# A change to a kernel

A Trainium2 kernel in raw Bass. Each change is traced through the code before it is run; then its result is given, and at the end why.

## The inputs

From the reference program:

~~~python
D_MODEL = 1024
BATCH = 1
SEQ = 256
DEPTH = 2
CTX_LEN = 256
GRID_W = 64
D_MIX = D_MODEL
DIFF_HEADS = 4
DIFF_HEAD_DIM = 32
DIFF_V_DIM = 2 * DIFF_HEAD_DIM
DIFF_WIDTH = DIFF_HEADS * DIFF_V_DIM
HGRN_HEADS = 4
HGRN_K = 128
HGRN_V = 128
HGRN_WIDTH = HGRN_HEADS * HGRN_V
HGRN_CHUNK = 32
SWA_Q_HEADS = 4
SWA_KV_HEADS = 2
SWA_GROUP = SWA_Q_HEADS // SWA_KV_HEADS
SWA_HEAD_DIM = 64
SWA_WIDTH = SWA_Q_HEADS * SWA_HEAD_DIM
WINDOW = 128
Q_BLOCK = 128
D_FF = 2816
N_EXPERTS = 8
TOP_K = 2
ROPE_BASE = 10000.0
NORM_EPS = 1e-6
IN_SIZES = (DIFF_WIDTH,) * 3 + (HGRN_WIDTH,) * 5 + (SWA_WIDTH, SWA_KV_HEADS * SWA_HEAD_DIM, SWA_KV_HEADS * SWA_HEAD_DIM)
D_IN = sum(IN_SIZES)
N_DENSE = (DEPTH + 1) // 2
N_MOE = DEPTH // 2
F32 = jnp.float32
kernel_name = 'hymba_style_diffusion_hybrid_trunk'
_drawn_inputs = setup_inputs
def setup_inputs(seed: int = 0) -> dict:
    key = jax.random.key(seed)
    ks = jax.random.split(key, 24)
    nrm = lambda k, shape, s: jax.random.normal(k, shape, F32) * s
    gain = lambda k, shape: 1.0 + 0.02 * jax.random.normal(k, shape, F32)
    return {
        'x': nrm(ks[0], (BATCH, SEQ, D_MODEL), 1.0),
        'c': nrm(ks[1], (BATCH, D_MODEL), 1.0),
        'ctx': nrm(ks[2], (BATCH, CTX_LEN, D_MODEL), 1.0),
        'c_ctx': nrm(ks[3], (D_MODEL,), 1.0),
        'ada_w': nrm(ks[4], (DEPTH, D_MODEL, 6 * D_MODEL), 0.5 * D_MODEL ** -0.5),
        'ada_b': nrm(ks[5], (DEPTH, 6 * D_MODEL), 0.02),
        'norm_mix_g': gain(ks[6], (DEPTH, D_MODEL)),
        'norm_ffn_g': gain(ks[7], (DEPTH, D_MODEL)),
        'w_in': nrm(ks[8], (DEPTH, D_MODEL, D_IN), D_MODEL ** -0.5),
        'w_out': nrm(ks[9], (DEPTH, D_MIX, D_MODEL), D_MIX ** -0.5),
        'diff_qk_norm_g': gain(ks[10], (DEPTH, 2, DIFF_HEAD_DIM)),
        'diff_lambda': nrm(ks[11], (DEPTH, 4, DIFF_HEAD_DIM), 0.1),
        'diff_subln_g': gain(ks[12], (DEPTH, DIFF_V_DIM)),
        'hgrn_lb_logits': nrm(ks[13], (2, DEPTH, HGRN_WIDTH), 0.5),
        'hgrn_norm_g': gain(ks[14], (DEPTH, HGRN_V)),
        'swa_qk_norm_g': gain(ks[15], (DEPTH, 2, SWA_HEAD_DIM)),
        'swa_sink': nrm(ks[16], (DEPTH, SWA_Q_HEADS), 0.5),
        'ffn_w1': nrm(ks[17], (N_DENSE, D_MODEL, D_FF), D_MODEL ** -0.5),
        'ffn_w3': nrm(ks[18], (N_DENSE, D_MODEL, D_FF), D_MODEL ** -0.5),
        'ffn_w2': nrm(ks[19], (N_DENSE, D_FF, D_MODEL), D_FF ** -0.5),
        'moe_router': nrm(ks[20], (N_MOE, D_MODEL, N_EXPERTS), D_MODEL ** -0.5),
        'moe_w1': nrm(ks[21], (N_MOE, N_EXPERTS, D_MODEL, D_FF), D_MODEL ** -0.5),
        'moe_w3': nrm(ks[22], (N_MOE, N_EXPERTS, D_MODEL, D_FF), D_MODEL ** -0.5),
        'moe_w2': nrm(ks[23], (N_MOE, N_EXPERTS, D_FF, D_MODEL), D_FF ** -0.5),
    }
def setup_inputs(seed=0):
    import zlib
    import numpy as np
    out = dict(_drawn_inputs(seed))
    spreads = {}
    factors = {'norm_mix_g': 6.389,
     'norm_ffn_g': 3.872,
     'diff_qk_norm_g': 8.0,
     'diff_lambda': 2.712,
     'diff_subln_g': 50.52,
     'hgrn_lb_logits': 8.0,
     'hgrn_norm_g': 6.904,
     'swa_qk_norm_g': 8.0,
     'swa_sink': 8.0}
    for name, (base, spread) in spreads.items():
        noise = np.random.default_rng([zlib.crc32(name.encode()), seed]).standard_normal(out[name].shape)
        drawn = base * np.exp(spread * noise) if base else spread * noise
        out[name] = jnp.asarray(drawn.astype(out[name].dtype))
    for name, factor in factors.items():
        out[name] = (out[name] * factor).astype(out[name].dtype)
    return out
~~~

## The kernel

This version passes the check below. Parts that the changes do not touch are left out, as marked.

~~~python
from contextlib import ExitStack
import math
import numpy as np
import concourse.bass as bass
import concourse.mybir as mybir
F32 = mybir.dt.float32
U8 = mybir.dt.uint8
BF16 = mybir.dt.bfloat16
I32 = mybir.dt.int32
ALU = mybir.AluOpType
ACT = mybir.ActivationFunctionType
AX = mybir.AxisListType
P = 128
D = 1024
KC = D // P
NT = 4
CTX_TILES, LAT_TILES = (0, 1), (2, 3)
DEPTH = 2
# ... lines 19 to 22 left out
EPS = 1e-6
# ... lines 24 to 28 left out
FT = [(0, 512), (512, 512), (1024, 512), (1536, 512), (2048, 512), (2560, 256)]
# ... lines 30 to 50 left out
        for half, pos in enumerate((row, col)):
# ... lines 52 to 82 left out
def trunk(nc, t):
    ctx = ExitStack()
    with ctx:
# ... lines 86 to 88 left out
        def S(name):
            if name not in sems:
                sems[name] = ctx.enter_context(nc.semaphore(name))
            return sems[name]
        X = sb("X", [P, NT, D])
# ... lines 94 to 98 left out
        MT = sb("MT", [P, DEPTH, 6, KC, 2])
# ... lines 100 to 113 left out
        NEGH = sb("NEGH", [P, 64])
        STAT = sb("STAT", [P, 3, 96])
        PS = ctx.enter_context(nc.psum_tensor("PS", [P, 8, 512], F32))
        def B(i):
            return PS[:, i, :]
        def kc(name, w=None):
            return K[:, K_AT[name]:K_AT[name] + (w or K_WIDTH[name])]
        ident = kc(K_ID)
        def A(at, *shape):
            n = int(np.prod(shape))
            a = int(at * 256)
            v = ARENA[:, a:a + n]
            names = "abcde"[:len(shape)]
            if len(shape) == 1:
                return v
            return v.rearrange(f"p ({' '.join(names)}) -> p {' '.join(names)}", **dict(zip(names[1:], shape[1:])))
# ... lines 130 to 145 left out
        XN = A(24, NT, D)
        HT = A(0, KC, 512)
        TMP = A(108, NT, 512)
        TMP2 = A(116, NT, 512)
        QKT = A(108, 4, 512)
        CT = A(116, 3, 512)
        AST = A(122, 6, 32, 2)
        EX = A(24, 4, 2, 512)
# ... lines 154 to 164 stand in the diff
            v = ARENA[:, 256 * at:256 * (at + kib)].bitcast(BF16).rearrange(
                "p (h a b) -> p h a b", h=2, b=shape[-1])
# ... lines 167 to 173 stand in the diff
        FTMP = A(61, 8, 512)
        in_layer0 = {
            "proj_mm": 8 * NT, "proj_act": 5 * NT, "proj_dve": 3 * NT,
            "qk_sq": 2, "qk_ss": 2, "qk_ms": 2, "qk_rstd": 2, "qk_x": 1 + NT, "qk_gained": 4, "qk_turned": 12,
# ... lines 178 to 180 left out
            "o_added": 2 * NT, "out_mm": 2 * NT}
# ... lines 182 to 187 left out
        def since(L, name):
            return L * in_layer0[name]
# ... lines 190 to 196 left out
        items = {}
        def rows_of(v):
            return v.rearrange("p k n -> p (k n)").rearrange("p (c n) -> p c n", n=D)
        def item(key, place, pieces, used, split=False, part=lambda v: v):
            loads[place] += 16 * len(pieces)
            it = dict(place=place, full=loads[place], raw=part(RAW_AT[place]),
                      place_free=sorted({free[b] for b in BLOCKS[place] if b in free}),
                      loads=[(ada_view(RAW_AT[place]) if where == "ada" else
                              RAW_AT[place][:, :, where] if where else rows_of(part(RAW_AT[place])), src)
# ... lines 206 to 209 left out
            if split:
                kind = "H" if place[0] == "H" else "W"
                users = slot_users[kind]
                hi, lo = (HSPLIT if kind == "H" else WSPLIT)[len(users) % 2]
# ... lines 214 to 240 left out
        SPLIT_ITEMS = [(w, n) for n in range(len(FT)) for w in ("w1", "w3")] + [("w2", n) for n in range(6)]
# ... lines 242 to 245 left out
        for L in range(DEPTH):
# ... lines 247 to 250 left out
            for g, key in enumerate(dict.fromkeys(u[0] for u in units)):
                c0, w = next((u[3], u[4]) for u in units if u[0] == key)
                last = max(i for i, u in enumerate(units) if u[0] == key)
# ... lines 254 to 270 left out
            if L == 0:
                for key in FFN_LOADS:
# ... lines 273 to 276 left out
                    elif key[0] == "w2":
                        rows = min(4 * P, D_FF - 4 * P * n)
                        src = t["ffn_w2"][0][4 * P * n:4 * P * n + rows, :].rearrange("(c p) n -> p c n", p=P)
                        item(key, place, [(None, src)], ("ffn_y_mm", n + 1), split=True,
                             part=lambda v, r=rows // P: v[:, 0:2 * r, :])
# ... lines 282 to 290 left out
        def act_split(act, key):
            it, raw = items[key], raw_full(act, key)
            if it["slot_free"]:
                act.wait_ge(S(it["slot_free"][0]), it["slot_free"][1])
            act.activation(it["hi"], raw, ACT.Copy).then_inc(S("split_hi"), 1)
        def dve_split(dve, key):
            it = items[key]
            dve.wait_ge(S("split_hi"), it["number"])
            dve.tensor_tensor(it["lo"], it["raw"], it["hi"], ALU.subtract).then_inc(S("split_lo"), 1)
        def pe_parts(pe, key):
            it = items[key]
            pe.wait_ge(S("split_lo"), it["number"])
# ... lines 303 to 307 left out
        def stage_end(eng, me):
            eng.drain().then_inc(S(f"{me}_stage_done"), 1)
            stage_count[me] += 1
            for other in ENG:
                if other != me:
                    eng.wait_ge(S(f"{other}_stage_done"), stage_count[me])
# ... lines 314 to 327 left out
        for L in range(DEPTH):
# ... lines 329 to 373 left out
        def dve_ada_cp(dve, L, i, step):
# ... lines 375 to 377 left out
            if kind == "gate":
                half = g % 2
                dve.tensor_copy(gate(L, i - 1, r)[:, 512 * half:512 * half + 512], B(b)).then_inc(S("ada_cp"), 1)
                return
            src = B(b)[:, 0:32].rearrange("p (c m h r) -> p m h c r", c=4, m=2, h=2)
            for m in {0: (0, 1), 1: (3,), 2: (4,)}[i]:
                ins = dve.tensor_copy(MT[:, L, m, :, :].rearrange("p (h c) r -> p h c r", h=2), src[:, m % 2])
            ins.then_inc(S("ada_cp"), 1)
        def dve_ada_gain(dve, L, m):
            g = {1: GMIX, 4: GFFN}[m]
            dve.wait_ge(S("ada_cp"), ada_first[L, 0 if m == 1 else 2] + 1)
            dve.scalar_tensor_tensor(out=MT[:, L, m, :, :], in0=MT[:, L, m, :, :], scalar=1.0, in1=bc(g[:, L, :], 2, 2),
                                     op0=ALU.add, op1=ALU.mult).then_inc(S("ada_gained"), 1)
        def norm_tiles(L, which):
            return list(range(NT)) if which == 0 else list(tiles(L))
        def act_squares(act, v):
            L, which = divmod(v, 2)
            tt = norm_tiles(L, which)
            for j, x in enumerate(tt):
                if v == 0 and x % 2 == 0:
                    act.wait_ge(S("ctx_loaded" if x == 0 else "x_loaded"), 16)
                if v == 2:
                    act.wait_ge(S("ffn_added"), 2 * x + 2)
                if which == 1:
# ... lines 402 to 407 stand in the diff
            n, tt, v = "norm_", norm_tiles(L, which), 2 * L + which
            if v == 0:
                act_setup(act)
            if v == 0:
                act_squares(act, 0)
# ... lines 413 to 422 stand in the diff
                                   scale=MT[:, L, 3 * which + 1, k, r:r + 1]).then_inc(S(n + "ht_act"), 1)
# ... lines 424 to 459 stand in the diff
                    pe_ada_spread(pe, 0, 0, 0)
                ahead = 5 if v == 0 else 4
                if k >= ahead:
                    taken = k - ahead
                    pe.wait_ge(S(n + ("ht_act" if taken % 2 else "ht_dve")), 8 * v + nr * (taken // 2 + 1))
                for x in tt:
                    mm = pe.transpose(B(turn_bank(v, k))[:, P * x:P * x + P], XN[:, x, P * k:P * k + P], ident)
                mm.then_inc(S(n + "tp"), 1)
        FIRST = 6 * NT
        FILL_BANKS = (7, 6)
        def proj_places(L):
            seen = {"act": 0, "dve": 0}
            for n, (key, u, kind, c0, w, eng) in enumerate(proj_units(L)):
# ... lines 473 to 485 left out
        def pe_proj_mm(pe, L, n, k):
            key, u, kind, w, eng, bank, i = list(proj_places(L))[n]
            slot, part = items[key, L]["raw"], proj_part(L, key, u, w)
            if kind == "T":
                mm = pe.matmul(B(bank)[:, part], slot[:, k, P * u:P * u + P], HT[:, k, part], start=k == 0, stop=k == KC - 1)
            else:
                mm = pe.matmul(B(bank)[:, part], HT[:, k, P * u:P * u + P], slot[:, k, part], start=k == 0, stop=k == KC - 1)
            if k == KC - 1:
                mm.then_inc(S("proj_mm"), 1)
        def pe_proj_first(pe, L):
            for n, (key, u, kind, w, eng, bank, i) in enumerate(list(proj_places(L))[:FIRST]):
# ... lines 497 to 504 left out
                for k in range(KC):
                    if n == 0:
                        pe.wait_ge(S("norm_ht_act" if k % 2 else "norm_ht_dve"), 16 * L + 2 * (k // 2 + 1))
# ... lines 508 to 521 left out
        def act_proj_one(act, L, n):
            key, u, kind, w, eng, bank, i = list(proj_places(L))[n]
            act.wait_ge(S("proj_mm"), since(L, "proj_mm") + n + 1)
            if key == "bq":
                part = proj_part(L, key, u, w)
                act.activation(Q[:, u, part], B(bank)[:, part], ACT.Silu).then_inc(S("proj_act"), 1)
# ... lines 528 to 530 left out
            else:
                d = 0 if key == "bff" else 1
                act.activation(FG[d][:, u, :], B(bank), ACT.Sigmoid)
                act.activation(KE[d][:, u, :], B(bank), ACT.Sigmoid, scale=-1.0).then_inc(S("proj_act"), 1)
# ... lines 535 to 541 left out
        def dve_proj_one(dve, L, n):
            key, u, kind, w, eng, bank, i = list(proj_places(L))[n]
            part = proj_part(L, key, u, w)
            dve.wait_ge(S("proj_mm"), since(L, "proj_mm") + n + 1)
            dve.tensor_copy({"aqk": AQK, "c": CQKV, "av": AV}[key][:, u, part], B(bank)[:, part]).then_inc(S("proj_dve"), 1)
# ... lines 547 to 564 left out
        def dve_qk(dve, L):
# ... lines 566 to 572 left out
            dve.tensor_reduce(STAT[:, 0, 0:64], TMP.rearrange("p a (g d) -> p (a g) d", d=32), AX.X, ALU.add).then_inc(S(n + "ss"), 1)
            dve.tensor_reduce(STAT[:, 0, 64:88].rearrange("p (a g) -> p a g", g=6),
                              TMP2[:, :, 0:384].rearrange("p a (g d) -> p a g d", d=64), AX.X, ALU.add).then_inc(S(n + "ss"), 1)
            dve.wait_ge(S(n + "rstd"), since(L, n + "rstd") + 2)
            dve.tensor_tensor(a3, a3, bc(STAT[:, 2, 0:64], 2, 32), ALU.mult).then_inc(S(n + "x"), 1)
            for x in range(NT):
                v = CQKV[:, x, 0:384].rearrange("p (g d) -> p g d", d=64)
                dve.tensor_tensor(v, v, bc(STAT[:, 2, 64 + 6 * x:70 + 6 * x], 2, 64), ALU.mult).then_inc(S(n + "x"), 1)
# ... lines 581 to 589 left out
        def pool_qk(pool, L):
            n = "qk_"
            pool.wait_ge(S(n + "ss"), since(L, n + "ss") + 2)
            pool.tensor_scalar(STAT[:, 1, 0:64], STAT[:, 0, 0:64], 1.0 / 32, EPS, ALU.mult, ALU.add).then_inc(S(n + "ms"), 1)
            pool.tensor_scalar(STAT[:, 1, 64:88], STAT[:, 0, 64:88], 1.0 / 64, EPS, ALU.mult, ALU.add).then_inc(S(n + "ms"), 1)
            pool.wait_ge(S(n + "ms"), since(L, n + "ms") + 2)
            pool.tensor_tensor(STAT[:, 2, 0:64], STAT[:, 1, 0:64], NEGH[:, :], ALU.pow).then_inc(S(n + "rstd"), 1)
            pool.tensor_tensor(STAT[:, 2, 64:88], STAT[:, 1, 64:88], NEGH[:, 0:24], ALU.pow).then_inc(S(n + "rstd"), 1)
            pool.wait_ge(S(n + "gained"), since(L, n + "gained") + 4)
            for x in LAT_TILES:
                for src, dim, g, kcos, ksin in ((AQK[:, x, :], 32, 16, K_C32, K_S32),
# ... lines 601 to 616 left out
                    pool.tensor_tensor(src, TMP[:, x, 0:w], TMP2[:, x, 0:w], ALU.add).then_inc(S(n + "rotated"), 1)
# ... lines 618 to 672 left out
        def pe_levels(pe, L):
            ts = list(tiles(L))
# ... lines 675 to 700 left out
        def act_levels(act, L):
            taken = 0
            for n_level in range(len(LEVELS)):
                for p in range(2):
                    act_cross_keys(act, L, n_level, p)
                    done = KC * gate_units(L) * (2 * n_level + p + 1) // 16 // KC
# ... lines 707 to 711 left out
        def dve_take(dve, L, p, n_level):
            ts = list(tiles(L))
            a, nt = P * ts[0], len(ts)
# ... lines 715 to 745 left out
        def pe_mix(pe, L):
# ... lines 747 to 750 left out
        def act_mix(act, L):
# ... lines 752 to 761 left out
        def pe_states(pe, L):
# ... lines 763 to 793 left out
        def act_states(act, L):
            n = "s_"
            rows, nt = out_rows(L)
# ... lines 797 to 803 left out
            for j in range(nt):
                act.wait_ge(S(n + "o"), since(L, n + "o") + j + 1)
                for h in range(NH):
                    act.activation(SQJ[:, j, P * h:P * h + P], B(j)[:, P * h:P * h + P], ACT.Square,
                                   accum_out=STAT[:, 0, 48 + NH * j + h:49 + NH * j + h]).then_inc(S(n + "sq"), 1)
        def dve_states(dve, L):
            n = "s_"
            rows, nt = out_rows(L)
            for i in range(3):
                for d in range(2):
# ... lines 814 to 817 left out
                    for h in range(NH):
# ... lines 819 to 821 left out
                        else:
                            total = TB[d][:, NT * h + x:NT * h + x + 1]
                            dve.scalar_tensor_tensor(out=SST[:, i, d, h, :], in0=SST[:, i - 1, d, h, :], scalar=total,
                                                     in1=ps, op0=ALU.mult, op1=ALU.add).then_inc(S(n + "st"), 1)
            for step in (0, 1, 2, 4, 5):
                dve_post(dve, L, step)
            for j, x in enumerate(tiles(L)):
                dve.wait_ge(S(n + "rstd"), since(L, n + "rstd") + j + 1)
# ... lines 830 to 833 left out
        def pool_states(pool, L):
            nt = out_rows(L)[1]
            b = NH * nt
            pool.wait_ge(S("dp_ss"), L + 1)
            pool.tensor_scalar(STAT[:, 1, 0:b], STAT[:, 0, 0:b], 1.0 / 64, EPS, ALU.mult, ALU.add).then_inc(S("dp_ms"), 1)
            pool.wait_ge(S("dp_ms"), L + 1)
            pool.tensor_tensor(STAT[:, 2, 0:b], STAT[:, 1, 0:b], NEGH[:, 0:b], ALU.pow).then_inc(S("dp_rstd"), 1)
            for j in range(nt):
                a, b = 48 + NH * j, 48 + NH * j + NH
                pool.wait_ge(S("s_sq"), since(L, "s_sq") + NH * (j + 1))
                pool.tensor_scalar(STAT[:, 1, a:b], STAT[:, 0, a:b], 1.0 / 128, EPS, ALU.mult, ALU.add).then_inc(S("s_ms"), 1)
                pool.wait_ge(S("s_ms"), since(L, "s_ms") + j + 1)
                pool.tensor_tensor(STAT[:, 2, a:b], STAT[:, 1, a:b], NEGH[:, 0:NH], ALU.pow).then_inc(S("s_rstd"), 1)
        def out_rows(L):
            ts = list(tiles(L))
            return slice(ts[0], ts[-1] + 1), len(ts)
        def dve_post(dve, L, step):
            n = "dp_"
            rows, nt = out_rows(L)
# ... lines 853 to 855 left out
            elif step == 1:
                dve.wait_ge(S(n + "sq"), L + 1)
                dve.tensor_reduce(STAT[:, 0, 0:NH * nt].rearrange("p (a g) -> p a g", g=NH),
                                  sq.rearrange("p a (g d) -> p a g d", d=64), AX.X, ALU.add).then_inc(S(n + "ss"), 1)
# ... lines 860 to 863 left out
            elif step == 4:
                dve.wait_ge(S(n + "rstd"), L + 1)
                for j, x in enumerate(tiles(L)):
                    mv = MIXAC[:, x, 0:256].rearrange("p (g d) -> p g d", d=64)
                    dve.tensor_tensor(mv, mv, bc(STAT[:, 2, NH * j:NH * j + NH], 2, 64), ALU.mult).then_inc(S(n + "x"), 1)
            elif step == 5:
                dve.wait_ge(S(n + "x"), since(L, n + "x") + nt)
# ... lines 871 to 876 left out
        def pe_qkt(pe, L):
# ... lines 878 to 883 left out
            for b in range(7):
# ... lines 885 to 887 left out
                mm.then_inc(S(n + "tp"), 1)
# ... lines 889 to 947 left out
        def act_att(act, L):
            n, us = "a_", units(L)
            act_proj_one(act, L, FIRST)
            for s in range(len(us) + 3):
                if s < len(us):
# ... lines 953 to 957 left out
                    if kind == "D":
                        for m in range(2):
                            ins = act.activation(EX[:, s % 4, m, 0:nk], B(2 * (s % 2) + m)[:, 0:nk], ACT.Exp,
                                                 bias=AST[:, 1, s, m:m + 1], scale=32 ** -0.5,
                                                 accum_out=AST[:, 2, s, m:m + 1])
                    else:
                        act.activation(AST[:, 3, s, 0:1], SINK[:, L, h:h + 1], ACT.Exp, bias=AST[:, 1, s, 0:1])
                        ins = act.activation(EX[:, s % 4, 0, 0:nk], B(2 * (s % 2))[:, 0:nk], ACT.Exp, bias=AST[:, 1, s, 0:1],
                                             scale=64 ** -0.5, accum_out=AST[:, 2, s, 0:1])
# ... lines 967 to 978 left out
        def dve_att(dve, L):
            n, us = "a_", units(L)
            for s in range(len(us) + 4):
# ... lines 982 to 988 left out
                if s < len(us):
# ... lines 990 to 998 left out
                    else:
                        dve.tensor_reduce(AST[:, 0, s, 0:1], B(2 * (s % 2))[:, 0:nk], AX.X, ALU.max).then_inc(S(n + "mx"), 1)
# ... lines 1001 to 1003 left out
                if 1 <= s <= len(us):
# ... lines 1005 to 1008 left out
                    if kind == "D":
# ... lines 1010 to 1015 left out
                        dve.scalar_tensor_tensor(out=e, in0=EX[:, u % 4, 1, 0:nk], scalar=AST[:, 5, u, 0:1], in1=e,
                                                 op0=ALU.mult, op1=ALU.add).then_inc(S(n + "p"), 1)
                    else:
                        dve.tensor_tensor(AST[:, 5, u, 0:1], AST[:, 2, u, 0:1], AST[:, 3, u, 0:1], ALU.add).then_inc(S(n + "ratio"), 1)
# ... lines 1020 to 1028 left out
        def pe_out(pe, L):
            n, ts = "o_", list(tiles(L))
            for k in range(KC):
                if k >= 4:
                    pe.wait_ge(S(n + "mt_lo"), KC * L + k - 3)
                for x in ts:
                    mm = pe.transpose(B(k % 4)[:, P * x:P * x + P], mix_block(x, k), ident)
                mm.then_inc(S(n + "tp"), 1)
            pe.wait_ge(S(n + "mt_lo"), KC * L + KC)
            for h in range(2):
                for half in range(2):
                    hi, lo = pe_parts(pe, ("out", L, h, half))
                    for i, x in enumerate(ts):
                        for j in range(KC // 2):
                            k = 4 * half + j
                            for m, (a, b) in enumerate(((MTH, hi), (MTH, lo), (MTL, hi))):
                                mm = pe.matmul(B(len(ts) * h + i), a[:, k, P * x:P * x + P], b[:, j, :],
# ... lines 1046 to 1051 stand in the diff
            n, a = "o_", P * tiles(L)[0]
            for half in range(2):
                act_split(act, ("out", L, 0, half))
            for k in range(KC):
                act.wait_ge(S(n + "tp"), KC * L + k + 1)
# ... lines 1057 to 1062 stand in the diff
            a = P * ts[0]
            for half in range(2):
                dve_split(dve, ("out", L, 0, half))
            for k in range(KC):
                dve.wait_ge(S(n + "mt_hi"), KC * L + k + 1)
                dve.tensor_tensor(MTL[:, k, a:], B(k % 4)[:, a:], MTH[:, k, a:],
                                  ALU.subtract).then_inc(S(n + "mt_lo"), 1)
            for half in range(2):
                dve_split(dve, ("out", L, 1, half))
            for h in range(2):
                for j, x in enumerate(ts):
                    i = len(ts) * h + j
                    dve.wait_ge(S("out_mm"), since(L, "out_mm") + i + 1)
                    if i >= 2:
                        dve.wait_ge(S(n + "added"), since(L, n + "added") + i - 1)
                    c = slice(512 * h, 512 * h + 512)
# ... lines 1079 to 1084 stand in the diff
        def pe_ffn(pe):
            pending = []
            for key in SPLIT_ITEMS:
                if key[0] == "w2":
                    if key[1] == 0:
# ... lines 1090 to 1092 left out
                    hi, lo = (v.rearrange("p k n -> p (k n)") for v in pe_parts(pe, key))
                    cs = range(4 * key[1], min(4 * key[1] + 4, FC))
                    last = key[1] == 5
                    def y_block(c, x):
                        for n, (a, w) in enumerate(((ACTH, hi), (ACTH, lo), (ACTL, hi))):
                            for h in range(2):
                                at = D * (c - 4 * key[1]) + 512 * h
# ... lines 1100 to 1102 left out
                    if last:
# ... lines 1104 to 1116 left out
                else:
                    b0, sem, ev = (0, "ffn_u_mm", "ffn_u") if key[0] == "w1" else (3, "ffn_v_mm", "ffn_act")
                    hi, lo, number = items[key]["hi"], items[key]["lo"], items[key]["number"]
                    pe.wait_ge(S("split_hi"), number)
                    for c, chunk in enumerate(ffn_chunks(key)):
# ... lines 1122 to 1131 left out
                        for w in (hi, lo):
                            if c == 0 and w is lo:
                                pe.wait_ge(S("split_lo"), number)
                            for k in range(KC):
                                if i == 0 and key[0] == "w1" and w is hi:
                                    pe.wait_ge(S("in_lo"), k + 1)
                                for x in (HTH, HTL) if w is hi else (HTH,):
                                    mm = pe.matmul(B(b0 + i % 3), w[:, k, P * c:P * c + P], x[:, k, :],
                                                   start=k == 0 and w is hi and x is HTH,
                                                   stop=k == KC - 1 and w is lo)
# ... lines 1142 to 1148 stand in the diff
                    act_split(act, SPLIT_ITEMS[SPLIT_ITEMS.index(key) + 1])
                if key[0] == "w2":
                    continue
                for c, chunk in enumerate(ffn_chunks(key)):
                    if ADA_CHUNKS.get(chunk, 0) % 4 == 3:
# ... lines 1154 to 1160 left out
                    else:
                        act.wait_ge(S("ffn_act"), i + 1)
                        act.activation(ACTH[:, i, :], UT[:, i % 4, :], ACT.Copy).then_inc(S("ffn_hi"), 1)
            act_squares(act, 2)
        def dve_ffn(dve):
# ... lines 1166 to 1171 stand in the diff
                    for i, step in pending:
                        dve_ada_cp(dve, 1, i, step)
                    dve_ada_gain(dve, 1, 4)
                if key != SPLIT_ITEMS[-1]:
                    dve_split(dve, SPLIT_ITEMS[SPLIT_ITEMS.index(key) + 1])
# ... lines 1177 to 1179 left out
                for c, chunk in enumerate(chunks):
# ... lines 1181 to 1194 left out
                if key[0] == "w3":
                    for c in range(len(chunks)):
                        i = 4 * key[1] + c
                        dve.wait_ge(S("ffn_hi"), i + 1)
                        dve.tensor_tensor(ACTL[:, i, :], UT[:, i % 4, :], ACTH[:, i, :],
                                          ALU.subtract).then_inc(S("ffn_lo"), 1)
            for x in range(NT):
# ... lines 1202 to 1205 left out
                for h in range(2):
                    c = slice(512 * h, 512 * h + 512)
                    dve.wait_ge(S("ffn_gated"), 2 * x + h + 1)
                    dve.tensor_tensor(X[:, x, c], X[:, x, c], FTMP[:, 2 * x + h, :], ALU.add).then_inc(S("ffn_added"), 1)
        SLOTS = 96
        NPIECE, NSLOT = 24, 8
        HALF, HB = D_FF // 2, FC // 2
        RAW = [A(at, 3 * D) for at in (40, 52, 64, 76, 96, 108, 0, 12)]
        EARLY = 6
        WHI = [v.bitcast(BF16).rearrange("p (n two) -> p n two", two=2)[:, :, 1] for v in RAW]
        WLO = [A(at, 3 * D // 2).bitcast(BF16) for at in (24, 30, 88, 120, 126, 132, 138, 144)]
# ... lines 1217 to 1254 left out
        def dve_route(dve):
# ... lines 1256 to 1273 left out
            dve.tensor_tensor(RT[:, 8, :, :], RT[:, 3, :, :], RT[:, 4, :, :], ALU.add).then_inc(S("r_sel"), 1)
# ... lines 1275 to 1318 left out
        def piece_words(q):
            return 2 * HALF if q < 16 else D * (YBLOCKS[q - 16][1] - YBLOCKS[q - 16][0])
        def sp_slot_free(sp, i, q):
            if q < 8:
                sp.wait_ge(S("m_used"), USED * i + 13 + q)
            elif q % 4 == 3:
                sp.wait_ge(S("m_full"), FULL * i + 3 * (q // 4 - 1))
            else:
                sp.wait_ge(S("m_used"), USED * i + USED + 3 * (q // 4 - 2) + q % 4 + 1)
        def sp_piece(sp, i, e, q):
            sp_slot_free(sp, i, q)
            if q == 16:
                sp.sem_inc(S("m_w2_next"), 1)
            if q < 16:
                half, k = q // 8, 2 * (q % 4)
                w = t["moe_w3" if q % 8 >= 4 else "moe_w1"][0, bass.ds(e, 1), P * k:P * k + 2 * P,
                                                           HALF * half:HALF * half + HALF]
                src = w.rearrange("a (k p) n -> p (a k) n", p=P)
                dst = RAW[q % NSLOT][:, 0:2 * HALF].rearrange("p (k n) -> p k n", k=2)
            else:
                c0, c1 = YBLOCKS[q - 16]
                w = t["moe_w2"][0, bass.ds(e, 1), P * c0:P * c1, :]
                src = w.rearrange("a (c p) n -> p (a c) n", p=P)
                dst = RAW[q % NSLOT][:, 0:D * (c1 - c0)].rearrange("p (c n) -> p c n", n=D)
            sp.dma_start(dst, src).then_inc(S(f"m_raw{q % NSLOT}"), 16)
# ... lines 1344 to 1349 stand in the diff
            with sp.Fori(0, n) as c:
                with sp.Fori(0, N_EXP - 1) as e:
                    i, later = sp.snap(c * N_EXP + e), sp.snap(e + 1)
                    for q in range(NSLOT, NPIECE):
                        sp_piece(sp, i, e, q)
                    for q in range(NSLOT):
                        sp_piece(sp, i + 1, later, q)
                for q in range(NSLOT, NPIECE):
                    sp_piece(sp, c * N_EXP + N_EXP - 1, N_EXP - 1, q)
                for q in range(NSLOT):
                    sp_piece(sp, c * N_EXP + N_EXP, 0, q)
        def pe_gather(pe, i):
            pe.wait_ge(S("m_onehot"), 2 * i + 2)
            for k in range(KC):
                for n, (part, x) in enumerate(((XLH, 0), (XLH, 1), (XLL, 0), (XLL, 1))):
                    mm = pe.matmul(B(GBANK + k // 4)[:, SLOTS * (k % 4):SLOTS * (k % 4) + SLOTS],
                                   part[:, x, P * k:P * k + P], PH[:, x, :], start=n == 0, stop=n == 3)
# ... lines 1367 to 1379 left out
        def pe_moe(pe):
            def uv_piece(i, q, bank0):
                pe.wait_ge(S("m_lo"), NPIECE * i + q + 1)
                hi, lo = WHI[q % NSLOT], WLO[q % NSLOT]
# ... lines 1384 to 1396 left out
            def y_piece(i, q):
                pe.wait_ge(S("m_lo"), NPIECE * i + q + 1)
                hi, lo = WHI[q % NSLOT], WLO[q % NSLOT]
                c0, c1 = YBLOCKS[q - 16]
                for c in range(c0, c1):
                    if c in (0, HB):
                        pe.wait_ge(S("m_ae_lo"), 2 * i + c // HB + 1)
                    half, s0 = c // HB, SLOTS * (c % HB)
# ... lines 1405 to 1450 left out
        def dve_tokens(dve, i):
            for h in range(2):
                dve.wait_ge(S("m_he_hi"), 2 * i + h + 1)
                dve.tensor_tensor(HEL[:, 4 * h:4 * h + 4, :], B(GBANK + h)[:, 0:4 * SLOTS].rearrange("p (k s) -> p k s", s=SLOTS),
                                  HEH[:, 4 * h:4 * h + 4, :], ALU.subtract).then_inc(S("m_he_lo"), 1)
# ... lines 1456 to 1462 left out
        def act_silu_u(act, i, half):
            for n, (b0, b1) in enumerate(GROUPS):
                act.wait_ge(S("m_full"), FULL * i + 6 * half + n + 1)
                act.activation(UA[half][:, SLOTS * b0:SLOTS * b1], B(UBANK + n)[:, 0:SLOTS * (b1 - b0)],
                               ACT.Silu).then_inc(S("m_u"), 1)
        def dve_add(dve, x, count):
            for h in range(2):
                dve.wait_ge(S("m_scattered"), count + h + 1)
                v = Y[:, x, 512 * h:512 * h + 512]
                dve.tensor_tensor(v, B(YBANK + h), v, ALU.add).then_inc(S("m_added"), 1)
        def dve_hidden(dve, i, half):
            for n, (b0, b1) in enumerate(GROUPS):
                dve.wait_ge(S("m_full"), FULL * i + 6 * half + 3 + n + 1)
                dve.wait_ge(S("m_u"), 6 * i + 3 * half + n + 1)
                v = UA[half][:, SLOTS * b0:SLOTS * b1]
                dve.tensor_tensor(v, B(VBANK + n)[:, 0:SLOTS * (b1 - b0)], v, ALU.mult).then_inc(S("m_hidden"), 1)
            dve.wait_ge(S("m_hidden"), 6 * i + 3 * half + 3)
            dve.tensor_tensor(AEL[half], UA[half], AEH[half], ALU.subtract).then_inc(S("m_ae_lo"), 1)
# ... lines 1481 to 1492 left out
        def dve_moe(dve):
            def body(i, e):
                for q in range(NPIECE):
                    n = piece_words(q)
                    dve.wait_ge(S(f"m_raw{q % NSLOT}"), 16 * (3 * i + q // NSLOT + 1))
                    dve.tensor_tensor(WLO[q % NSLOT][:, 0:n], RAW[q % NSLOT][:, 0:n], WHI[q % NSLOT][:, 0:n],
                                      ALU.subtract).then_inc(S("m_lo"), 1)
# ... lines 1500 to 1522 left out
        def dve_moe_last(dve):
            for j in range(4):
                v = Y[:, j // 2, 512 * (j % 2):512 * (j % 2) + 512]
                dve.tensor_tensor(v, B(4 + j), v, ALU.add).then_inc(S("y_added"), 1)
            dve.wait_ge(S("y_added"), 4)
        def dve_last(dve):
            dve.tensor_tensor(Y, Y, gate(1, 1, 1).unsqueeze(1).to_broadcast([P, 2, D]), ALU.mult).then_inc(S("y_gated"), 1)
            dve.wait_ge(S("y_gated"), 1)
            dve.tensor_tensor(X[:, 2:4, :], X[:, 2:4, :], Y, ALU.add).then_inc(S("x_done"), 1)
# ... lines 1532 to 1545 left out
        def pe_rows(pe):
            pe.wait_ge(S("rows_loaded"), 16 * len(ROW_LOADS))
            pe.transpose(B(ROWS_BANK)[:, 0:64], ROWS[0:64, :], ident[0:64, 0:64]).then_inc(S("rows_turned"), 1)
        def dve_setup(dve):
# ... lines 1550 to 1564 left out
            then(dve.tensor_tensor(LBT[:, 1, :, :], l0, LBT[:, 0, :, :], ALU.subtract))
            dve.tensor_tensor(LBT[:, 2, :, :], l1, LBT[:, 0, :, :], ALU.subtract).then_inc(S("lb_ready"), 1)
            for L in range(DEPTH):
                for j in range(2):
                    then(dve.tensor_tensor(LAMV[:, L, 2 * j, :], LAMV[:, L, 2 * j, :], LAMV[:, L, 2 * j + 1, :], ALU.mult))
                    then(dve.tensor_reduce(LAM[:, L, j:j + 1], LAMV[:, L, 2 * j, :], AX.X, ALU.add))
            dve.sem_inc(S("lam_ready"), 1)
            dve.wait_ge(S("setup_exp"), 1)
            then(dve.tensor_tensor(LBT[:, 3, :, :], LBT[:, 1, :, :], LBT[:, 2, :, :], ALU.add))
# ... lines 1574 to 1576 left out
            then(dve.tensor_tensor(LBT[:, 2, :, :], LBT[:, 2, :, :], LBT[:, 1, :, :], ALU.add))
            then(dve.tensor_tensor(LBT[:, 4, :, :], LBT[:, 2, :, :], LBT[:, 1, :, :], ALU.subtract))
            then(dve.tensor_scalar(LBT[:, 5, :, :], LBT[:, 4, :, :], -1.0, 1.0, ALU.mult, ALU.add))
            for L in range(DEPTH):
                lam_init = 0.8 - 0.6 * math.exp(-0.3 * L)
                then(dve.tensor_tensor(LAM[:, L, 4:5], LAM[:, L, 3:4], LAM[:, L, 2:3], ALU.subtract))
                then(dve.tensor_scalar(LAM[:, L, 5:6], LAM[:, L, 4:5], -lam_init, None, ALU.add))
        def dve_fill(dve):
            dve.memset(SC[:, :, :], 0.0).then_inc(S("filled"), 1)
            dve.memset(NEGH[:, :], -0.5).then_inc(S("filled"), 1)
# ... lines 1587 to 1591 left out
            act.wait_ge(S("vecs_copied"), 1)
            act.activation(SC[:, :, 0:2], B(ROWS_BANK)[:, 0:16].rearrange("p (r k) -> p k r", r=2),
                           ACT.Silu).then_inc(S("sc_ready"), 1)
        def act_setup(act):
            act.wait_ge(S("lb_ready"), 1)
# ... lines 1597 to 1604 stand in the diff
                sp.dma_start(ROWS[r0:r1, :], src).then_inc(S("rows_loaded"), 16)
            sp.dma_start(K[:, :], t["consts"]).then_inc(S("consts_loaded"), 16)
            sp.dma_start(X[:, 0:2, :], t["ctx"][0].rearrange("(a p) n -> p a n", p=P)).then_inc(S("ctx_loaded"), 16)
            sp.dma_start(X[:, 2:4, :], t["x"][0].rearrange("(a p) n -> p a n", p=P)).then_inc(S("x_loaded"), 16)
            for key, it in items.items():
                if key[0] == "ada" and key[2] == 0:
                    L = key[1]
# ... lines 1612 to 1617 stand in the diff
                    sp.wait_ge(S(sem), value)
                for dst, src in it["loads"]:
                    sp.dma_start(dst, src).then_inc(S(f"ring_full_{it['place']}"), 16)
            sp_moe(sp)
            sp.wait_ge(S("x_done"), 1)
            sp.dma_start(t["out"][0].rearrange("(a p) n -> p a n", p=P), X[:, 2:4, :]).then_inc(S("stored"), 16)
            sp.wait_ge(S("stored"), 16)
        @block.tensor
        def _(pe):
            pe.wait_ge(S("consts_loaded"), 16)
            pe_rows(pe)
            pe.wait_ge(S("sc_ready"), 1)
# ... lines 1630 to 1640 stand in the diff
                else:
                    pe.wait_ge(S("norm_ht_act"), 28)
                    pe.wait_ge(S("norm_ht_dve"), 28)
                    pe_route(pe)
                stage_end(pe, "pe")
            pe_moe_first(pe)
            stage_end(pe, "pe")
            pe_moe(pe)
            stage_end(pe, "pe")
            pe_moe_last(pe)
            stage_end(pe, "pe")
        @block.scalar
        def _(act):
# ... lines 1654 to 1663 stand in the diff
                else:
                    act_route(act)
                stage_end(act, "act")
            act_tokens(act, 0)
            stage_end(act, "act")
            act_moe(act)
            stage_end(act, "act")
            stage_end(act, "act")
        @block.gpsimd
        def _(pool):
            for L in range(DEPTH):
                if L == 0:
                    pool_norm(pool, 0)
                for stage in (pool_qk, pool_levels, pool_states):
# ... lines 1678 to 1684 stand in the diff
            for _ in range(3):
                stage_end(pool, "pool")
        @block.vector
        def _(dve):
            dve_fill(dve)
            for L in range(DEPTH):
                dve_mix(dve, L)
                stage_end(dve, "dve")
                dve_levels(dve, L)
                stage_end(dve, "dve")
# ... lines 1695 to 1701 stand in the diff
                else:
                    dve_route(dve)
                stage_end(dve, "dve")
            dve.sem_inc(S("m_pt"), 1)
            dve_onehot(dve, 0)
            dve_tokens(dve, 0)
            stage_end(dve, "dve")
            dve_moe(dve)
            stage_end(dve, "dve")
            stage_end(dve, "dve")
# ... lines 1712 to 1716 left out
def kernel(**inputs):
# ... lines 1718 to 1726 left out
    t["out"] = nc.dram_tensor("out_x", (1, 256, D), F32, kind="ExternalOutput").ap()
# ... lines 1728 to 1730 left out
~~~

## The check

Each version is built for the chip and then run in the instruction-level simulator with its race detector on. The run must end, and the outputs must be finite and agree with the reference within bounds. A version can fail by a data race, a semaphore race, a deadlock, NaN or inf, wrong values, a read of memory that it has not written, or a refusal by the build. The simulator fills memory that was never written with NaN and refuses most reads of bytes that still belong to an earlier tile. The race detector takes semaphore waits and drains, with what follows from them, as order. Queue order serves between TensorE's matmuls and transposes, except in the row-tile case below; on another engine it does not order a compute instruction's write after an earlier compute instruction's read, whatever the distance. It also counts as data races, when nothing orders them, two engines on one PSUM bank and 32-partition quadrant, reads included; two matmuls from different row tiles of one tiling mode into one bank and quadrant; and two Pool instructions in which different Q7 cores both read or both write the same 16 partitions, the cores being counted from each operand's start partition. A wait on an engine's compute instruction covers its earlier compute instructions. Most reads of SBUF or PSUM bytes last written under another tensor's name are refused, padding included.

## Change 1, to the kernel above

~~~diff
--- before.py
+++ after.py
@@ -154,11 +154,11 @@
         AT = A(124, 2, 512)
         SQ = A(124, NT, 256)
         SQJ = A(40, NT, 512)
-        SQX = [A(0, NT, D), A(93, NT, D), A(93, NT, D), A(20, NT, D)]
+        SQX = [A(0, NT, D), A(93, NT, D), A(93, NT, D), A(8, NT, D)]
         LAMV = A(68, DEPTH, 4, 32)
         ROWS = A(57, P)
         MASKF = A(60, len(LEVELS) * P)
-        YT = A(24, 2, 512)
+        YT = A(56, 2, 512)
         ADAB = [A(124, 512), A(101, 512)]
         MROW = [A(126, 512), A(103, 512)]
         def parts(at, kib, *shape):
@@ -167,7 +167,7 @@
             return v[:, 0], v[:, 1]
         ACTH, ACTL = parts(16, 44, FC, 512)
         HTH, HTL = parts(113, 16, KC, 512)
-        MTH, MTL = parts(0, 16, KC, 512)
+        MTH, MTL = parts(40, 16, KC, 512)
         WSPLIT = [parts(61 + 16 * i, 16, KC, 512) for i in range(2)]
         HSPLIT = [parts(145 + 8 * i, 8, KC // 2, 512) for i in range(2)]
         UT = A(93, 4, 512)
@@ -402,6 +402,14 @@
                     act.wait_ge(S("o_added"), since(L, "o_added") + len(tt) + j + 1)
                 act.activation(SQX[v][:, x, :], X[:, x, :], ACT.Square,
                                accum_out=STAT[:, 0, x:x + 1]).then_inc(S("norm_ss"), 1)
+        TURNS = {0: [[], [], [(0, k) for k in range(4)],
+                     [(j, k) for j in (1, 2) for k in range(4)] + [(j, k) for k in range(4, KC) for j in range(3)]
+                     + [(3, k) for k in range(KC)]],
+                 1: [[], [(j, k) for j in range(2) for k in (0, 1, 4, 5, 6, 7, 2, 3)]]}
+        def n2_turned(L, r, k):
+            order = [turn for part in TURNS[L] for turn in part]
+            last = [order.index((j, k)) for j, x in enumerate(norm_tiles(L, 1)) if x // 2 == r or (x, r) == (2, 0)]
+            return NT * KC * L + max(last) + 1
         def turn_bank(v, k):
             return (0, 1, 2, 3, 5, 0, 1, 2)[k] if v == 0 else k % 4
         def act_norm(act, L, which):
@@ -413,10 +421,13 @@
             if v == 0:
                 act_ada_row(act, 0, 0)
                 act.wait_ge(S("ada_gained"), 1)
-            if v == 1:
-                act_split(act, SPLIT_ITEMS[0])
-            for k in range(1, KC, 2):
-                act.wait_ge(S(n + "tp"), KC * v + k + 1)
+            for r, k in [(r, k) for r in sorted({x // 2 for x in tt}) for k in range(1, KC, 2)] if which else []:
+                act.wait_ge(S("n2_tp"), n2_turned(L, r, k))
+                act.activation(HT[:, k, 256 * r:256 * r + 256], B(k)[:, 256 * r:256 * r + 256], ACT.Identity,
+                               bias=MT[:, L, 3 * which, k, r:r + 1],
+                               scale=MT[:, L, 3 * which + 1, k, r:r + 1]).then_inc(S(n + "ht_act"), 1)
+            for k in range(1, KC, 2) if which == 0 else ():
+                act.wait_ge(S(n + "tp"), KC * L + k + 1)
                 for r in sorted({x // 2 for x in tt}):
                     act.activation(HT[:, k, 256 * r:256 * r + 256], B(turn_bank(v, k))[:, 256 * r:256 * r + 256], ACT.Identity,
                                    bias=MT[:, L, 3 * which, k, r:r + 1],
@@ -424,36 +435,68 @@
         def pool_norm(pool, v):
             n, (L, which) = "norm_", divmod(v, 2)
             tt = norm_tiles(L, which)
+            if which:
+                for j, x in enumerate(tt):
+                    done = NT * L + j + 1
+                    pool.wait_ge(S(n + "ss"), 4 * v + j + 1)
+                    pool.tensor_scalar(STAT[:, 1, x:x + 1], STAT[:, 0, x:x + 1], 1.0 / D, EPS, ALU.mult,
+                                       ALU.add).then_inc(S("n2_ms"), 1)
+                    pool.wait_ge(S("n2_ms"), done)
+                    pool.tensor_tensor(STAT[:, 2, x:x + 1], STAT[:, 1, x:x + 1], NEGH[:, 0:1], ALU.pow).then_inc(S("n2_rstd"), 1)
+                return
             a, b = tt[0], tt[-1] + 1
             pool.wait_ge(S(n + "ss"), 4 * v + len(tt))
             if v == 0:
                 pool.wait_ge(S("filled"), 2)
             pool.tensor_scalar(STAT[:, 1, a:b], STAT[:, 0, a:b], 1.0 / D, EPS, ALU.mult, ALU.add).then_inc(S(n + "ms"), 1)
-            pool.wait_ge(S(n + "ms"), v + 1)
+            pool.wait_ge(S(n + "ms"), L + 1)
             pool.tensor_tensor(STAT[:, 2, a:b], STAT[:, 1, a:b], NEGH[:, 0:b - a], ALU.pow).then_inc(S(n + "rstd"), 1)
+        def dve_n2_row(dve, L, j):
+            x = norm_tiles(L, 1)[j]
+            dve.wait_ge(S("n2_rstd"), NT * L + j + 1)
+            dve.tensor_scalar(XN[:, x, :], X[:, x, :], STAT[:, 2, x:x + 1], None, ALU.mult).then_inc(S("n2_xn"), 1)
+        def dve_n2_turned(dve, L, r):
+            for k in range(0, KC, 2):
+                dve.wait_ge(S("n2_tp"), n2_turned(L, r, k))
+                dve.tensor_scalar(HT[:, k, 256 * r:256 * r + 256], B(k)[:, 256 * r:256 * r + 256],
+                                  MT[:, L, 4, k, r:r + 1], MT[:, L, 3, k, r:r + 1],
+                                  ALU.mult, ALU.add).then_inc(S("norm_ht_dve"), 1)
         def dve_norm(dve, L, which):
             n, tt, v = "norm_", norm_tiles(L, which), 2 * L + which
             if v == 0:
                 dve_setup(dve)
-            dve.wait_ge(S(n + "rstd"), v + 1)
+            if which:
+                return
+            dve.wait_ge(S(n + "rstd"), L + 1)
             for x in tt:
                 dve.tensor_scalar(XN[:, x, :], X[:, x, :], STAT[:, 2, x:x + 1], None, ALU.mult).then_inc(S(n + "xn"), 1)
             if v == 0:
                 dve_ada_cp(dve, 0, 0, 0)
                 dve_ada_gain(dve, 0, 1)
                 dve.wait_ge(S("ada_gained"), 1)
-            if v == 1:
-                dve_split(dve, SPLIT_ITEMS[0])
             for k in range(0, KC, 2):
-                dve.wait_ge(S(n + "tp"), KC * v + k + 1)
+                dve.wait_ge(S(n + "tp"), KC * L + k + 1)
                 for r in sorted({x // 2 for x in tt}):
                     dve.tensor_scalar(HT[:, k, 256 * r:256 * r + 256], B(turn_bank(v, k))[:, 256 * r:256 * r + 256],
                                       MT[:, L, 3 * which + 1, k, r:r + 1], MT[:, L, 3 * which, k, r:r + 1],
                                       ALU.mult, ALU.add).then_inc(S(n + "ht_dve"), 1)
+        def pe_n2_turn(pe, L, i):
+            tt = norm_tiles(L, 1)
+            nt = len(tt)
+            for j, k in TURNS[L][i]:
+                pe.wait_ge(S("n2_xn"), NT * L + j + 1)
+                if nt <= k < 2 * nt:
+                    pe.wait_ge(S("o_added"), since(L, "o_added") + k + 1)
+                if j == 3:
+                    pe.wait_ge(S("norm_ht_act" if k % 2 else "norm_ht_dve"), 8 + k // 2 + 1)
+                pe.transpose(B(k)[:, P * tt[j]:P * tt[j] + P], XN[:, tt[j], P * k:P * k + P],
+                             ident).then_inc(S("n2_tp"), 1)
         def pe_norm(pe, L, which):
             n, tt, v = "norm_", norm_tiles(L, which), 2 * L + which
             nr = len({x // 2 for x in tt})
-            pe.wait_ge(S(n + "xn"), 4 * v + len(tt))
+            if which:
+                return
+            pe.wait_ge(S(n + "xn"), 4 * L + len(tt))
             for k in range(KC):
                 if v == 0 and k == 5:
                     pe_ada_mm(pe, 0, 3)
@@ -1046,6 +1089,8 @@
                                                start=k == 0 and m == 0, stop=k == KC - 1 and m == 2)
                         if half == 1:
                             mm.then_inc(S("out_mm"), 1)
+                        if half == 1 and h == 1:
+                            pe_n2_turn(pe, L, i)
                     if half == 0:
                         mm.then_inc(S("out_half"), 1)
         def act_out(act, L):
@@ -1057,6 +1102,8 @@
                 act.activation(MTH[:, k, a:], B(k % 4)[:, a:], ACT.Copy).then_inc(S(n + "mt_hi"), 1)
             for half in range(2):
                 act_split(act, ("out", L, 1, half))
+            if L == 0:
+                act_split(act, SPLIT_ITEMS[0])
             act_squares(act, 2 * L + 1)
         def dve_out(dve, L):
             n, ts = "o_", list(tiles(L))
@@ -1079,6 +1126,12 @@
                     dve.tensor_tensor(YT[:, i % 2, :], B(i), gate(L, 0, x // 2)[:, c], ALU.mult).then_inc(S(n + "gated"), 1)
                     dve.wait_ge(S(n + "gated"), since(L, n + "gated") + i + 1)
                     dve.tensor_tensor(X[:, x, c], X[:, x, c], YT[:, i % 2, :], ALU.add).then_inc(S(n + "added"), 1)
+                    if h == 1 and j >= 1:
+                        dve_n2_row(dve, L, j - 1)
+            if L == 0:
+                dve_n2_turned(dve, L, 0)
+            dve_n2_row(dve, L, len(ts) - 1)
+            dve_n2_turned(dve, L, 1)
         def ffn_chunks(key):
             m = SPLIT_ITEMS.index(key)
             return range(4 * m, 4 * m + FT[key[1]][1] // P)
@@ -1142,7 +1195,7 @@
                         mm.then_inc(S(sem), 1)
         def act_ffn(act):
             for k in range(KC):
-                act.wait_ge(S("norm_ht_act" if k % 2 else "norm_ht_dve"), 8 + 2 * (k // 2 + 1))
+                act.wait_ge(S("norm_ht_act" if k % 2 else "norm_ht_dve"), 12 + k // 2 + 1)
                 act.activation(HTH[:, k, :], HT[:, k, :], ACT.Copy).then_inc(S("in_hi"), 1)
             for key in SPLIT_ITEMS:
                 if key != SPLIT_ITEMS[-1]:
@@ -1166,6 +1219,7 @@
             for k in range(KC):
                 dve.wait_ge(S("in_hi"), k + 1)
                 dve.tensor_tensor(HTL[:, k, :], HT[:, k, :], HTH[:, k, :], ALU.subtract).then_inc(S("in_lo"), 1)
+            dve_split(dve, SPLIT_ITEMS[0])
             pending = []
             for key in SPLIT_ITEMS:
                 if key == ("w2", 0):
@@ -1344,6 +1398,7 @@
         def sp_moe(sp):
             for other in ENG:
                 sp.wait_ge(S(f"{other}_stage_done"), EARLY_STAGE)
+            sp.wait_ge(S("o_added"), since(1, "o_added") + 2 * len(LAT_TILES))
             for q in range(NSLOT):
                 sp_piece(sp, 0, 0, q)
             n = sp.value_load(NROUND[0:1, 0:1], min_val=1, max_val=NROUNDS)
@@ -1597,8 +1652,8 @@
             act.wait_ge(S("lam_ready"), 1)
             act.activation(LAM[:, :, 2:4], LAM[:, :, 0:2], ACT.Exp)
             act.activation(LBT[:, 1:3, :, :], LBT[:, 1:3, :, :], ACT.Exp).then_inc(S("setup_exp"), 1)
-        FFN_STAGE = 4
-        EARLY_STAGE = 8
+        FFN_STAGE = 3
+        EARLY_STAGE = 7
         @block.sync
         def _(sp):
             for r0, r1, src in ROW_LOADS:
@@ -1612,6 +1667,7 @@
                     if L == 1:
                         for other in ENG:
                             sp.wait_ge(S(f"{other}_stage_done"), FFN_STAGE)
+                        sp.wait_ge(S("norm_ss"), 8)
                     sp.dma_start(ADAB[L][0:12, :], t["ada_b"][L].rearrange("(a n) -> a n", n=512)).then_inc(
                         S("adab_loaded"), 16)
                 for sem, value in it["place_free"]:
@@ -1630,11 +1686,12 @@
             for j in range(3):
                 pe_ada_mm(pe, 0, j)
             for L in range(DEPTH):
-                for stage in (pe_mix, pe_levels, pe_states, pe_out):
+                for stage in (pe_mix, pe_levels, pe_states):
                     stage(pe, L)
                     if L == 1 and stage == pe_states:
                         pe.sem_inc(S("m_used"), USED - NSLOT + EARLY)
                     stage_end(pe, "pe")
+                pe_out(pe, L)
                 pe_norm(pe, L, 1)
                 if L == 0:
                     pe_ffn(pe)
@@ -1654,10 +1711,10 @@
             act_load(act)
             act_silu_c(act)
             for L in range(DEPTH):
-                for stage in (act_mix, act_levels, act_states, act_out):
-                    if stage:
-                        stage(act, L)
+                for stage in (act_mix, act_levels, act_states):
+                    stage(act, L)
                     stage_end(act, "act")
+                act_out(act, L)
                 act_norm(act, L, 1)
                 if L == 0:
                     act_ffn(act)
@@ -1678,7 +1735,6 @@
                     stage(pool, L)
                     stage_end(pool, "pool")
                 pool_norm(pool, 2 * L + 1)
-                stage_end(pool, "pool")
                 if L == 0:
                     pool_norm(pool, 2)
                 stage_end(pool, "pool")
@@ -1695,7 +1751,6 @@
                 dve_states(dve, L)
                 stage_end(dve, "dve")
                 dve_out(dve, L)
-                stage_end(dve, "dve")
                 dve_norm(dve, L, 1)
                 if L == 0:
                     dve_ffn(dve)
~~~

### Trace

1. The diff in order:
- `SQX[3]` moves from 20 to 8, `YT` from 24 to 56, `MTH/MTL` from 0 to 40 KiB.
- `TURNS`, `n2_turned`, `pe_n2_turn`, `dve_n2_row` and `dve_n2_turned` are new, on semaphores `n2_ms`, `n2_rstd`, `n2_xn`, `n2_tp` and PSUM banks 0-7.
- `act_norm`, `pool_norm`, `dve_norm` and `pe_norm` handle `which == 1` separately. The `norm_tp`, `norm_xn`, `norm_ms` and `norm_rstd` counts become per L.
- `act_split(SPLIT_ITEMS[0])` moves into `act_out`, and its `dve_split` moves behind the HTL loop.
- `act_ffn` waits on `12 + k // 2 + 1`.
- `sp_moe` gains an `o_added` wait, and the `ADAB[1]` load gains `norm_ss >= 8`.
- Stage constants drop to 3 and 7; one barrier per layer goes on every engine.

2. Arena addresses. `XN` is 24..40 and `HT` 0..16. `parts(40, 16, ...)` holds two bf16 8 KiB halves, 40..56. `YT` is 2·512·4 = 4 KiB, 56..60. `SQX[3]` is used only for tiles 2 and 3, so 16..24. `SQX[1]` is 93..109. These are disjoint within the merged stage. `SQJ` (40..48), `EX` (24..40) and `ROWS` (57) belong to earlier stages, and `MASKF` starts at 60. The full arena map and the raw places are left out.

3. Stage counts. Each engine has three `stage_end` calls and one after norm/FFN: 4 per layer, then 3. `FFN_STAGE` 3 is the end of states in layer 0, and `EARLY_STAGE` 7 is 4 + 3, the same point in layer 1. The barriers agree.

4. Changed counters. `norm_ss` runs 4, 8, 12, 14, and pool waits `4 * v + j + 1`: 5..8 for v=1, 13..14 for v=3. `norm_xn` for v=2 waits 4+4 = 8, matching two full norms. `norm_tp` for v=2 waits 8+k+1. `norm_ms` and `norm_rstd` reach 1, then 2. `norm_ht_*` gains 8 for v=0, 8 for v=1 (four at r=0, four at r=1), 8 for v=2, 4 for v=3: 28, as the route wait wants. `16 * L` at projection also holds. `act_ffn` at k=0 waits 13, which is r=1, k=0; at k=7 it waits 16. These close.

5. Could PE block before work that its own wait needs? In layer 0, `pe_n2_turn` does nothing at i=0 and 1. At i=2 it wants `n2_xn >= 1`. `dve_n2_row(L, 0)` is issued after h=1, j=1, needing `out_mm` 6, which the i=1 matmul already carries. The row needs `n2_rstd` 1, hence `norm_ss` 5, hence `o_added` 5. At i=3 the final `out_mm` 8 precedes the turns, so rows 1 and 2 can follow. Turns with j=3 need row 3, which DVE issues after `dve_n2_turned(0, 0)`.

6. That last pair could form a cycle. The order list puts (0,0..3) at 0-3, (1,·) at 4-7, (2,0..3) at 8-11, k=4..7 with j=0..2 at 12-23, and (3,k) at 24+k. `n2_turned(0,0,k)` is 9 for k=0, 12 for k=3, 15 for k=4, 24 for k=7. All are met before any (3,k), so DVE passes and issues row 3. `n2_turned(0,1,k)` is 25+k, at most 32, matching the 32 increments. No cycle.

7. PSUM hazards in layer 0. Out matmuls use banks 0-3 for h=0 and 4-7 for h=1. A transpose into banks 0-3 follows `n2_xn`, which completes after DVE read them. Bank k in 4..7 waits `o_added >= k + 1`, exactly the evacuation of that bank. The Trainium skill's PSUM page makes bank × quadrant the unit of collision, so tile 3 landing in a bank being read for r=0 matters: (3,k) waits `8 + k // 2 + 1` from the engine that reads bank k. The r=0 read itself waits for tile 2 as well, through `(x, r) == (2, 0)`. At k=7 ACT's r=0 read gives 12, and PE waits 12. Closed.

8. Layer 1: `nt` = 2, banks 0-3 for output. Row 0 follows `added` i=3. Bank 2 waits 8+3 = 11 and bank 3 waits 12. Banks 4-7 were last used before the states barrier. `n2_turned` starts at 32 and takes (1,k), at positions 8..15; `n2_xn` is 5, then 6. Reads of columns 256:512 match tiles 2 and 3.

9. Same-engine order. `dve_n2_row` reads `X` that DVE wrote; the path `o_added` → ACT square → `norm_ss` → pool → `n2_rstd` → DVE supplies a semaphore. Pool's `pow` reads `STAT[:, 1, x]` after `n2_ms >= NT * L + j + 1`, values 1..4 then 5, 6. Successive tiles use other columns. Operands are SBUF for Pool, and PSUM reads stay on ACT and DVE.

10. FFN start without the barrier. PE writes banks 0.. after `in_lo >= 1`. That DVE instruction follows all DVE HT reads of PSUM, and its `in_hi` follows all ACT ones. `ACTH` overwrites `XN` on ACT after waits on `n2_tp` 32; `ACTL` over `MTL` and `YT` follows through `ffn_hi`. `HTH` at 113..129 has no printed user in out. `UT` over `SQX[1]` follows `norm_ss` consumers. Closed.

11. DMA side. `ADAB[1]` at 101..103 lies inside `SQX[1]`; `norm_ss >= 8` covers all four squares. MoE slots at 40..88 and 96..120 overlap `MTH` and `YT`; `o_added` 12 means every out matmul and YT read is done. Slots 6 and 7 (0..24) need `m_used` 19 and 20, while `pe_states` gives USED−8+6 = 18 with USED 20 implied by 13+7. The remaining increment is left out; it guarded HT already, and HT follows the squares.

12. Early split. `act_split(SPLIT_ITEMS[0])` now stands before `act_squares(1)`. It needs the first w1 load, while SP may stop at `norm_ss >= 8` before the first layer-1 ada item. If that ada item preceded w1 0 in `items`, the two would wait on each other. `FFN_LOADS` is left out, as are `place_free` values; printed lines show no such order. `split_hi` and `split_lo` numbering keeps its order, since DVE splits out h=1 and then item 0, before item 1. The w1 item's low half is awaited only after the high-half products, and `dve_split` depends only on `in_hi`, so this part does not cycle.

13. Weighing: arithmetic and bank guards all close on printed lines. The riskiest new access is the transpose (3,k) into a bank being read for r=0, closed by `pe.wait_ge(S("norm_ht_act" if k % 2 else "norm_ht_dve"), 8 + k // 2 + 1)`. Remaining doubt is the load order in step 12 and hidden arena users. The forecast is a pass.

Verdict before the run: it passes the check (chance of passing: 77 in 100).

### Result

The version passed the check.

## Why change 1 passed

A near version failed with a data race:

~~~text
PsumBankConflict: PSUM bank conflict (core 0): PE WRITE(PS) and the earlier Activation READ(PS) both use PSUM bank 1, partitions 0-31, and nothing orders them: the earlier instruction is Activation instruction #222 and engine PE is only synchronized with Activation instructions through #220.
Prior Instruction I-16114 : ACT Activation wait:S[n2_tp]>=6 out=[dt.float32@ARENA_set+512:[[41216, 128], [1, 256]]] in=[dt.float32@PS_set+512:[[4096, 128], [1, 256]], dt.float32@MT_set+50:[[192, 128], [1, 1]], dt.float32@MT_set+66:[[192, 128], [1, 1]], 0] func=ActivationFunctionType.Identity  update:S[norm_ht_act]++1
[cut]
~~~

From that version to this one:

~~~diff
--- before.py
+++ after.py
@@ -409,5 +409,5 @@
         def n2_turned(L, r, k):
             order = [turn for part in TURNS[L] for turn in part]
-            last = [order.index((j, k)) for j, x in enumerate(norm_tiles(L, 1)) if x // 2 == r]
+            last = [order.index((j, k)) for j, x in enumerate(norm_tiles(L, 1)) if x // 2 == r or (x, r) == (2, 0)]
             return NT * KC * L + max(last) + 1
         def turn_bank(v, k):
@@ -488,4 +488,6 @@
                 if nt <= k < 2 * nt:
                     pe.wait_ge(S("o_added"), since(L, "o_added") + k + 1)
+                if j == 3:
+                    pe.wait_ge(S("norm_ht_act" if k % 2 else "norm_ht_dve"), 8 + k // 2 + 1)
                 pe.transpose(B(k)[:, P * tt[j]:P * tt[j] + P], XN[:, tt[j], P * k:P * k + P],
                              ident).then_inc(S("n2_tp"), 1)
@@ -1128,10 +1130,7 @@
                         dve_n2_row(dve, L, j - 1)
             if L == 0:
-                first = items[SPLIT_ITEMS[0]]
-                dve.wait_ge(S("split_hi"), first["number"])
-                dve.tensor_tensor(first["lo"][:, 0:4], first["raw"][:, 0:4], first["hi"][:, 0:4], ALU.subtract)
+                dve_n2_turned(dve, L, 0)
             dve_n2_row(dve, L, len(ts) - 1)
-            for r in sorted({x // 2 for x in ts}):
-                dve_n2_turned(dve, L, r)
+            dve_n2_turned(dve, L, 1)
         def ffn_chunks(key):
             m = SPLIT_ITEMS.index(key)
@@ -1221,7 +1220,5 @@
                 dve.wait_ge(S("in_hi"), k + 1)
                 dve.tensor_tensor(HTL[:, k, :], HT[:, k, :], HTH[:, k, :], ALU.subtract).then_inc(S("in_lo"), 1)
-            first = items[SPLIT_ITEMS[0]]
-            dve.tensor_tensor(first["lo"][:, 4:KC], first["raw"][:, 4:KC], first["hi"][:, 4:KC],
-                              ALU.subtract).then_inc(S("split_lo"), 1)
+            dve_split(dve, SPLIT_ITEMS[0])
             pending = []
             for key in SPLIT_ITEMS:
~~~

The weakest place is PSUM banks 0-7 in layer 0. ACT and DVE read columns 0:256 of bank k, and nothing but a wait keeps those reads apart from PE's transposes of tiles 2 and 3 into columns 256:512 of that bank. The checker and the Trainium skill's PSUM page both count a collision per bank and quadrant, so disjoint columns do not help.

Two lines keep it right. `or (x, r) == (2, 0)` makes the r=0 reader wait for tile 2: for k=1 it waits for `n2_tp` 10, since (2,1) is at index 9. For tile 3, PE waits `8 + k // 2 + 1`, which is 9 for k=1: eight increments come from the first norm, and the ninth is ACT's r=0 read of bank 1.

The near version had neither line. Its ACT read waited `S[n2_tp]>=6`, because (0,1) is at index 1 and (1,1) at index 5, and no PE wait covered that read. The message says PE was synchronized only through #220, and the read is #222. It does not name the writing transpose; likely it is (2,1). (3,1) was open too.

The added waits form no cycle. r=0 needs at most `n2_tp` 24, and (3,k) begins at index 24.

On a chip. No chip run of this version is shown, and a pass in the simulator leaves that open.

The trace in hindsight. Step 7, with the counts of step 6, decided it. Step 12 is false in "`dve_split` depends only on `in_hi`": it waits `S("split_hi")` for `it["number"]`. That increment is issued in `act_out`, ahead of ACT's `in_hi` work, so the conclusion stands. The recounted values hold: 9, 12, 15, 24, 25+k, `norm_ht` 28 and `o_added` 12. Step 11 inferred USED as 20 and relied on a left-out increment. Step 12 left the order of loads open. The pass settles both doubts for the simulator.

To carry over. When transposes into a PSUM bank start before another engine's reads of earlier columns are done, check for each remaining write whether the reader waits for it or it waits for the read, and then check the issue order for a cycle.
